# A change to a kernel

A Trainium2 kernel in raw Bass. Each change is traced through the code before it is run; then its result is given, and at the end why.

## The inputs

From the reference program:

~~~python
D_MODEL = 1024
BATCH = 1
SEQ = 128
DEPTH = 1
DEC_BATCH = 1
DEC_SEQ = 512
PAST_LEN = 256
GRID_W = 64
N_HEADS = 8
HEAD_DIM = 64
V_HEAD_DIM = 2 * HEAD_DIM
Q_WIDTH = N_HEADS * 2 * HEAD_DIM
ATTN_WIDTH = N_HEADS * V_HEAD_DIM
ROPE_AXIS_DIM = HEAD_DIM // 2
ROPE_BASE = 10000.0
Q_BLOCK = 128
CHUNK = 128
GMLP_WIDTH = D_MODEL
N_GMLP_GROUPS = 8
GMLP_GROUP_DIM = GMLP_WIDTH // N_GMLP_GROUPS
N_EXPERTS = 16
EC_CAPACITY_FACTOR = 2
D_EXPERT = 2048
IN_WIDTH = 2 * Q_WIDTH + ATTN_WIDTH + 2 * GMLP_WIDTH + 2 * D_MODEL
EPS = 1e-6
kernel_name = "hybrid_diffattn_gmlp_ecmoe_prefix_step"
_drawn_inputs = setup_inputs
def setup_inputs(seed: int = 0) -> dict:
    key = jax.random.key(seed)
    ks = jax.random.split(key, 32)
    f32 = jnp.float32
    nrm = lambda k, shape, s: jax.random.normal(k, shape, f32) * s
    D = D_MODEL
    return {
        'x_prompt': nrm(ks[0], (BATCH, SEQ, D), 1.0),
        'x_sample': nrm(ks[1], (DEC_BATCH, DEC_SEQ, D), 1.0),
        'cache_k': nrm(ks[2], (DEC_BATCH, DEPTH, PAST_LEN, N_HEADS, 2, HEAD_DIM), 1.0),
        'cache_v': nrm(ks[3], (DEC_BATCH, DEPTH, PAST_LEN, N_HEADS, V_HEAD_DIM), 1.0),
        'c': nrm(ks[4], (DEC_BATCH, D), 1.0),
        'c_ctx': nrm(ks[5], (D,), 1.0),
        'w_ada': nrm(ks[6], (DEPTH, D, 6 * D), D ** -0.5),
        'b_ada': nrm(ks[7], (DEPTH, 6 * D), 0.02),
        'norm1_g': 1.0 + nrm(ks[8], (DEPTH, D), 0.02),
        'norm2_g': 1.0 + nrm(ks[9], (DEPTH, D), 0.02),
        'w_in': nrm(ks[10], (DEPTH, D, IN_WIDTH), D ** -0.5),
        'q_norm_g': 1.0 + nrm(ks[11], (DEPTH, HEAD_DIM), 0.02),
        'k_norm_g': 1.0 + nrm(ks[12], (DEPTH, HEAD_DIM), 0.02),
        'lambda_q1': nrm(ks[13], (DEPTH, HEAD_DIM), 0.1),
        'lambda_k1': nrm(ks[14], (DEPTH, HEAD_DIM), 0.1),
        'lambda_q2': nrm(ks[15], (DEPTH, HEAD_DIM), 0.1),
        'lambda_k2': nrm(ks[16], (DEPTH, HEAD_DIM), 0.1),
        'subln_g': 1.0 + nrm(ks[17], (DEPTH, V_HEAD_DIM), 0.02),
        'gmlp_ln_g': 1.0 + nrm(ks[18], (DEPTH, GMLP_WIDTH), 0.02),
        'gmlp_ln_b': nrm(ks[19], (DEPTH, GMLP_WIDTH), 0.02),
        'w_spatial': nrm(ks[20], (DEPTH, N_GMLP_GROUPS, CHUNK, CHUNK), CHUNK ** -0.5),
        'b_spatial': 1.0 + nrm(ks[21], (DEPTH, N_GMLP_GROUPS, CHUNK), 0.02),
        'w_out': nrm(ks[22], (DEPTH, D, D), D ** -0.5),
        'w_router': nrm(ks[23], (DEPTH, D, N_EXPERTS), D ** -0.5),
        'w_gate_e': nrm(ks[24], (DEPTH, N_EXPERTS, D, D_EXPERT), D ** -0.5),
        'w_up_e': nrm(ks[25], (DEPTH, N_EXPERTS, D, D_EXPERT), D ** -0.5),
        'w_down_e': nrm(ks[26], (DEPTH, N_EXPERTS, D_EXPERT, D), D_EXPERT ** -0.5),
    }
def setup_inputs(seed=0):
    import zlib
    import numpy as np
    out = dict(_drawn_inputs(seed))
    spreads = {}
    factors = {'norm1_g': 3.367,
     'norm2_g': 2.952,
     'q_norm_g': 8.0,
     'k_norm_g': 3.112,
     'lambda_q1': 4.781,
     'lambda_k1': 5.044,
     'lambda_q2': 4.768,
     'lambda_k2': 4.994,
     'subln_g': 3.882,
     'gmlp_ln_g': 5.567,
     'gmlp_ln_b': 5.296,
     'b_spatial': 4.607}
    for name, (base, spread) in spreads.items():
        noise = np.random.default_rng([zlib.crc32(name.encode()), seed]).standard_normal(out[name].shape)
        drawn = base * np.exp(spread * noise) if base else spread * noise
        out[name] = __import__('jax').numpy.asarray(drawn.astype(out[name].dtype))
    for name, factor in factors.items():
        out[name] = (out[name] * factor).astype(out[name].dtype)
    return out
~~~

## The kernel

This version passes the check below. Parts that the changes do not touch are left out, as marked.

~~~python
from contextlib import ExitStack
import numpy as np
import concourse.bass as bass
from concourse import mybir
F32 = mybir.dt.float32
F32R = mybir.dt.float32r
U32 = mybir.dt.uint32
ALU = mybir.AluOpType
ACT = mybir.ActivationFunctionType
AX = mybir.AxisListType
P = 128
D = 1024
KT = D // P
LAT = 512
CTX = 128
NL = LAT // P
NT = NL + CTX // P
TOK = LAT + CTX
# ... lines 19 to 21 left out
HD = 64
VD = 128
G = 8
# ... lines 25 to 30 left out
EPS = 1e-6
LAMBDA_INIT = 0.8 - 0.6
CW = 512
CK = 4
NRAW = 3
NRAWX = 3
NRAWE = NRAW + NRAWX
# ... lines 38 to 49 stand in the diff
GATES = [4, 5, 10, 11]
# ... lines 51 to 57 stand in the diff
    before = [m for m in range(n) if RAW_SLOT[m] == RAW_SLOT[n]]
    return before[-1] if before else None
def is_in(kind):
    return kind in COLUMN
def amid(b):
    return b > 4 and b < NB and BLOCKS[b][0] == "ada"
# ... lines 64 to 68 left out
def split_slot(n):
    return SPLIT_SLOT[SPLIT_AT[n]]
def split_before(n):
    before = [m for m in SPLIT[:SPLIT_AT[n]] if split_slot(m) == split_slot(n)]
# ... lines 73 to 75 left out
    for b, (kind, j) in enumerate(BLOCKS[:FIRST_B]):
# ... lines 77 to 81 left out
PIECES = piece_plan()
# ... lines 83 to 90 stand in the diff
STAGE_AT = {s: n for n, s in enumerate(STAGED)}
NSTAGE = 3
# ... lines 93 to 115 left out
TRANSPOSED = [group_qk(0, g) for g in range(GROUPS_QK)]
# ... lines 117 to 145 left out
ORDER = [NL] + list(range(NL))
PLACE = {t: p for p, t in enumerate(ORDER)}
def second_halves():
    first = ORDER[0]
    steps = [("C", 0), ("N", first, 0), ("W", first, 1), ("X", first, 0), ("X", ORDER[1], 0), ("N", first, 1), ("R", first)]
    for p in range(1, NT):
        t, before = ORDER[p], ORDER[p - 1]
# ... lines 153 to 160 left out
    last = ORDER[-1]
# ... lines 162 to 181 left out
    half = HD // 4
# ... lines 183 to 191 left out
    rope = np.stack([a.reshape(NT, P, HD).transpose(1, 0, 2) for a in (cos, sin)], axis=1)
    ident = np.eye(P, dtype=np.float32)
    hilo = np.zeros((P, 2), np.float32)
    for strip in range(4):
        hilo[32 * strip:32 * strip + 2] = np.eye(2, dtype=np.float32)
    pick = np.zeros((P, 12, 2), np.float32)
    for a in range(12):
        pick[a, a] = 1.0
    return {"rope": rope.reshape(P, -1), "ident": ident, "hilo": hilo, "pick": pick.reshape(P, -1)}
def trunk_program(nc, A, O_y, O_ys, O_k, O_v):
    def scratch(name, shape):
        return nc.dram_tensor(name, shape, F32, kind="Internal").ap()
# ... lines 204 to 213 left out
    x_c = A["x_prompt"].rearrange("b p d -> p b d")
# ... lines 215 to 223 left out
    def chunk_source(n):
        kind, j = BLOCKS[n // 2]
        w = {"ada": w_ada, "wo": w_out}.get(kind, w_in)
        c = (COLUMN.get(kind, 0) + j) * CW
        r = (n % 2) * CK * P
        return w[r:r + CK * P, c:c + CW].rearrange("(k p) n -> p k n", p=P)
# ... lines 230 to 234 left out
        half, q = (i - 16) // 4, (i - 16) % 4
# ... lines 236 to 239 left out
    at = [base]
    def place(name, shape, dt=F32, offset=None):
        size = 4 * int(np.prod(shape[1:]))
        o = at[0] if offset is None else offset
        assert o + size <= end, (name, o + size - end)
        if offset is None:
            at[0] += (size + 31) // 32 * 32
        return nc.alloc_sbuf_tensor_at(name, list(shape), dt, offset=o)
# ... lines 248 to 253 stand in the diff
    LOW = at[0]
    ident = place("ident_sb", [P, P])
    cols = place("cols", [P, NROWS])
    mcol = place("mcol", [P, 4, KT, 2])
    amp1 = place("amp1", [P, KT, 2])
    amp2 = place("amp2", [P, KT, 2])
    var = place("var", [P, 40])
    root = place("root", [P, 40])
    rstd = place("rstd", [P, 40])
    newton = place("newton", [P, 40])
    lam = place("lam", [P, 8])
    w_r = place("w_r", [P, KT, E])
    g_sub = place("g_sub", [P, VD])
    KEEP = at[0]
    tab = place("tab", [P, 2, 2, NT, HD])
    gain = place("gain", [P, 2, HD])
    wspT = place("wspT", [P, G, P])
    bstat = place("bstat", [P, NT, 2, 6])
    mv = place("mv", [P, NT, 2])
    hilo = place("hilo_sb", [P, 2])
    pick = place("pick_sb", [P, 12, 2])
    b12 = place("b12", [12, CW])
    cond = place("cond", [P, KT, 32])
    m4 = place("m4", [P, 2, CW])
    grow = place("grow", [2, 2, CW])
    stage = place("stage", [P, NSTAGE, CW])
    WORK = at[0]
# ... lines 281 to 283 left out
    lamv = place("lamv", [P, 4, HD], offset=WORK + 4 * 4 * NT * CW)
    x_in = place("x_in", [P, NT, D], offset=WORK)
    x_junk = place("x_junk", [P, D], offset=WORK + 4 * NT * D)
    rows = place("rows", [NROWS, P], offset=WORK + 4 * NT * D + 4096)
    w_sp = place("w_sp", [P, G, P], offset=WORK + 4 * NT * D + 8192)
# ... lines 289 to 292 left out
    at[0] = base + (NRAW + 2) * SLOT
# ... lines 294 to 297 left out
    at[0] = base + (NRAW + NSPLIT + 2) * SLOT
# ... lines 299 to 302 left out
    at[0] = base + 2 * SLOT
# ... lines 304 to 308 left out
    at[0] = KEEP
# ... lines 310 to 319 left out
    at[0] = WORK - 512
# ... lines 321 to 323 left out
    at[0] = WORK + 4 * NT * D
# ... lines 325 to 338 left out
    at[0] = KEEP + 4 * (3 * NT + 2 * NPAST) * P
# ... lines 340 to 345 left out
    at[0] = KEEP + 4 * (5 * NT + 2 * NPAST) * P + 8 * D
# ... lines 347 to 355 left out
    at[0] = MID
    raw_x = place("raw_x", [P, NRAWX, CK, CW])
# ... lines 358 to 362 left out
    at[0] = KEEP
# ... lines 364 to 373 left out
    gate_c = place("gate_c", [CAP, E])
# ... lines 375 to 381 stand in the diff
        return bank_all[:, i, :]
    with ctx:
        def sem(name):
# ... lines 385 to 397 stand in the diff
        tab_ready, wspT_done, wspT_ready = sems("tab_ready wspT_done wspT_ready")
        sq_free, rstd_ready, swp_ready, qk_ready = sems("sq_free rstd_ready swp_ready qk_ready")
        qk_out = [sem(f"qk_out{i}") for i in range(2)]
        stage_out = [sem(f"stage_out{i}") for i in range(NSTAGE)]
        stage_mul, zn_pre, zn_ready = sems("stage_mul zn_pre zn_ready")
        qk_in, v_in = sem("qk_in"), [sem(f"v_in{i}") for i in range(2)]
        half_done, gate_out, gate_mul = sems("half_done gate_out gate_mul")
# ... lines 405 to 427 left out
        def raw_count(n):
            return 16 * (RAW_SLOT[:n].count(RAW_SLOT[n]) + 1)
        def wait_read(eng, n):
            b = n // 2
            kind, j = BLOCKS[b]
# ... lines 433 to 436 left out
            else:
                eng.wait_ge(piece_done, PIECE_AT[b, NT - 1] + 1)
# ... lines 439 to 442 left out
        def _(sp):
# ... lines 444 to 471 stand in the diff
                c = slice(h * P, h * P + P)
                sp.dma_start(q_h[:, :, :], tiles(q_d)[:, :, c]).then_inc(qk_in, 16)
                sp.dma_start(k_h[:, 0:NPAST], ck[:, :, h, :]).then_inc(qk_in, 16)
                sp.dma_start(k_h[:, NPAST:], tiles(k_d)[:, :, c]).then_inc(qk_in, 16)
            def load_v(h):
                p = h % 2
                if h >= 2:
                    sp.wait_ge(pv_done, NT * (h - 1))
# ... lines 480 to 486 stand in the diff
            sp.wait_ge(sq_free, 4)
# ... lines 488 to 524 left out
            def expert_loads(e, last):
                for i in range(EC):
# ... lines 527 to 529 left out
                    slot = EXPERT_SLOT[j % NRAWE]
                    src = expert_source(e, j) if j < EC else expert_source(e + 1, j - EC)
# ... lines 532 to 540 left out
        def _(act):
            def hi(n):
                act.wait_ge(raw_in[RAW_SLOT[n]], raw_count(n))
# ... lines 544 to 550 stand in the diff
                wait_read(act, SPLIT[i - NSPLIT])
                nc.scalar.activation(w_hi[:, i], raw_slot(slot), ACT.Copy).then_inc(hi_done, 1)
            def ahead(b):
                hi(2 * b + 2)
                hi(2 * b + 3)
# ... lines 556 to 575 stand in the diff
                    n = seen[0]
                    what, which, first, k = TRANSPOSED[n]
                    act.wait_ge(tr_done, n + 1)
                    ps = bank(head_bank(n))
                    if what == "a":
# ... lines 581 to 583 left out
                        nc.scalar.activation(out, ps[:, 0:k * P], ACT.Copy).then_inc(tr_emptied["a"], 1)
                    else:
                        for out, _, src in qk_parts(which, first, ps):
# ... lines 587 to 597 stand in the diff
                    nc.scalar.activation(lam[:, 2:4], lam[:, 0:2], ACT.Exp).then_inc(lam_exps, 1)
# ... lines 599 to 602 left out
                if (kind, j) == ("v", 1):
# ... lines 604 to 624 stand in the diff
                    act.wait_ge(piece_done, n + 1)
                    ps = bank(n % RING)
# ... lines 627 to 774 left out
            def expert(e, first, last):
                for i in range(EC):
# ... lines 777 to 790 left out
                    if not (last and j >= EC):
                        slot = EXPERT_SLOT[j % NRAWE]
# ... lines 793 to 803 left out
        def _(dve):
            chain = [0]
            def link(ins):
                chain[0] += 1
                ins.then_inc(dve_self, 1)
                dve.wait_ge(dve_self, chain[0])
# ... lines 810 to 816 stand in the diff
            def ahead(b):
                lo(2 * b + 2)
                lo(2 * b + 3)
            rooted = [0]
            def ask_root(ins):
                ins.then_inc(var_ready, 1)
            def finish_root(width, signal=None, c=0):
                rooted[0] += 1
                dve.wait_ge(root_done, rooted[0])
                r, t, v = rstd[:, c:c + width], newton[:, c:c + width], var[:, c:c + width]
                link(nc.vector.reciprocal(r, root[:, c:c + width]))
                link(nc.vector.tensor_tensor(t, r, r, ALU.mult))
                link(nc.vector.tensor_tensor(t, t, v, ALU.mult))
                link(nc.vector.tensor_scalar(t, t, -0.5, 1.5, ALU.mult, ALU.add))
                last = nc.vector.tensor_tensor(r, r, t, ALU.mult)
                if signal is None:
                    link(last)
                else:
                    last.then_inc(signal[0], 1)
                    dve.wait_ge(*signal)
# ... lines 837 to 850 stand in the diff
                        dve.wait_ge(grow_out[g % 2], 16)
                    nc.vector.tensor_scalar(grow[:, g % 2, :], bank(7)[0:2, :], 0.5 if g < 2 else 1.0, None, ALU.mult).then_inc(conv_ready, 1)
                else:
# ... lines 854 to 864 stand in the diff
                link(nc.vector.tensor_tensor(o, v, amp.unsqueeze(2).broadcast_to([P, n, P]), ALU.mult))
                return nc.vector.tensor_tensor(o, o, shift.unsqueeze(2).broadcast_to([P, n, P]), ALU.add)
            pending = []
            i_qk = [0]
            def qk_first():
                n = pending[0]
                dve.wait_ge(piece_out_act, emptied_before(PIECE_AT[n, NT - 1] + 1, "act"))
# ... lines 872 to 875 left out
            def qk_rest():
# ... lines 877 to 887 left out
                nc.vector.tensor_tensor(qk_raw[i % 2][:, :, :], qk_raw[i % 2][:, :, :], qk_swp[i % 2][:, :, :], ALU.add).then_inc(qk_ready, 1)
                i_qk[0] += 1
                pending.clear()
            def qk_low(n):
                what, which, first, _ = TRANSPOSED[n]
                dve.wait_ge(qk_hi, of_kind(n + 1, "qk"))
# ... lines 894 to 934 stand in the diff
                        for c in range(2):
                            g = gain[:, i, :].rearrange("p (a s c) -> p a s c", s=2, c=HD // 4)
                            g = g[:, :, ::-1, :] if c else g
                            for t in range(NT):
                                v = tab[:, i, c, t, :].rearrange("p (a s c) -> p a s c", s=2, c=HD // 4)
# ... lines 940 to 945 stand in the diff
                    link(nc.vector.tensor_scalar(lam[:, 5:6], lam[:, 4:5], -1.0, -LAMBDA_INIT, ALU.mult, ALU.add))
                if kind in ("q", "k"):
# ... lines 948 to 977 left out
                if b == SPATIAL_AFTER:
                    for i in range(2 * NT):
                        t, half = i // 2, i % 2
                        n = PIECE_AT["sp", i]
                        dve.wait_ge(piece_done, n + 1)
                        w = ob[:, t, half * CW:(half + 1) * CW].rearrange("p (g c) -> p g c", c=P)
# ... lines 984 to 990 stand in the diff
                dve.wait_ge(exp_done[0], u + 1)
# ... lines 992 to 995 left out
                nc.vector.scalar_tensor_tensor(out=p_0[:, p, 0:nk], in0=p_1[:, p, 0:nk], scalar=rin[:, 1:2], in1=p_0[:, p, 0:nk],
                                               op0=ALU.mult, op1=ALU.add).then_inc(a_done, 1)
# ... lines 998 to 1204 left out
            def expert(e, first, last):
                for i in range(EC):
# ... lines 1207 to 1230 left out
                    if not (last and j >= EC):
                        dve.wait_ge(hi_done, e * EC + (NSP + j + 1))
                        nc.vector.tensor_tensor(w_lo[:, j % NSPLIT], raw_slot(EXPERT_SLOT[j % NRAWE]), w_hi[:, j % NSPLIT],
                                                ALU.subtract).then_inc(lo_done, 1)
# ... lines 1235 to 1238 left out
            expert(E - 1, False, True)
# ... lines 1240 to 1257 stand in the diff
                else:
                    k0 = 4 * (p - KT)
                    h, l = h_hi[:, k0:k0 + 4, LAT:TOK], h_lo[:, k0:k0 + 4, LAT:TOK]
                    src = src.rearrange("p (k t) -> p k t", k=4)
                nc.gpsimd.tensor_tensor(l, src, h, ALU.subtract).then_inc(h_ready, 1)
            def swapped_part(i):
# ... lines 1264 to 1268 left out
                nc.gpsimd.tensor_tensor(v, v, rstd[:, 0:8 * NT].unsqueeze(2).broadcast_to([P, 8 * NT, HD]), ALU.mult).then_inc(pool_self, 1)
                pool.wait_ge(pool_self, i + 1)
                s = tab[:, 1 if i < 2 else 0, 1]
                for t in range(NT):
                    x = w[:, t, :].rearrange("p (s d) -> p s d", d=HD)
                    last = nc.gpsimd.tensor_tensor(x, x, s[:, t, :].unsqueeze(1).broadcast_to([P, 8, HD]), ALU.mult)
# ... lines 1275 to 1281 stand in the diff
                i = {"k": 0, "q": 2}[kind] + j
                pool.wait_ge(qk_ready, i + 1)
                c = j * CW
                src = qk_raw[i % 2]
                pool.dma_start(tiles(k_d if kind == "k" else q_d)[:, :, c:c + CW], src[:, :, :]).then_inc(qk_out[i % 2], 16)
# ... lines 1287 to 1289 left out
            for b in range(4, FIRST_B):
                kind, j = BLOCKS[b]
# ... lines 1292 to 1350 left out
        def _(pe):
            def split3(ps, hi, lo, wh, wl, first, last):
                nc.tensor.matmul(ps, hi, wh, start=first, stop=False)
# ... lines 1354 to 1383 stand in the diff
                    ps = piece(p)
                    for i in range(4):
                        t, k = (i, p) if p < KT else (NL, 4 * (p - KT) + i)
                        last = nc.tensor.transpose(ps[:, i * P:(i + 1) * P], x_in[:, t, k * P:(k + 1) * P], ident[:, :])
                    last.then_inc(piece_done, 1)
# ... lines 1389 to 1409 stand in the diff
                for g in range(4):
                    last = nc.tensor.transpose(bank(6)[:, g * P:(g + 1) * P], w_sp[:, 4 * i + g, :], ident[:, :])
                last.then_inc(wspT_done, 1)
            done = [0]
            def transposes(want):
                while done[0] < want:
                    n = done[0]
                    what, which, first, k = TRANSPOSED[n]
# ... lines 1418 to 1425 left out
                    for i in range(k):
                        m = first + i
                        if what == "a":
                            src = p_0[:, which % NP, m * P:(m + 1) * P]
                        else:
                            src = q_h[:, m, :] if m < NT else k_h[:, m - NT, :]
# ... lines 1432 to 1434 left out
            spatial_transposes(0)
# ... lines 1436 to 1463 stand in the diff
                    for i in range(2 * NT):
# ... lines 1465 to 1701 left out
~~~

## The check

Each version is built for the chip and then run in the instruction-level simulator with its race detector on. The run must end, and the outputs must be finite and agree with the reference within bounds. A version can fail by a data race, a semaphore race, a deadlock, NaN or inf, wrong values, a read of memory that it has not written, or a refusal by the build. The simulator fills memory that was never written with NaN and refuses most reads of bytes that still belong to an earlier tile.

## Change 1, to the kernel above

~~~diff
--- before.py
+++ after.py
@@ -38,12 +38,13 @@
 NR = 6
 NP = 3
 NSPLIT = 4
-BLOCKS = ([("ada", a) for a in range(4)]
+BLOCKS = ([("ada", a) for a in (0, 2, 1, 3)]
           + [("k", 0), ("k", 1), ("ada", 4), ("q", 0), ("ada", 5), ("q", 1), ("ada", 6), ("v", 0), ("ada", 7),
              ("zv", 0), ("ada", 8), ("zv", 1), ("ada", 9), ("v", 1), ("ada", 10), ("zu", 0), ("ada", 11), ("zu", 1),
              ("gb", 0), ("gb", 1), ("ga", 0), ("ga", 1), ("wo", 0), ("wo", 1)])
 COLUMN = {"q": 0, "k": 2, "v": 4, "zu": 6, "zv": 8, "ga": 10, "gb": 12}
 NB = len(BLOCKS)
+ADA_AT = {a: i for i, a in enumerate(j for kind, j in BLOCKS if kind == "ada")}
 FIRST_WO = NB - 2
 PRE = 2 * NB
 EC = 24
@@ -51,7 +52,9 @@
 VEC = {0: 0, 1: 0, 2: 1, 3: 1, 6: 2, 7: 2, 8: 3, 9: 3}
 SPATIAL_AFTER = BLOCKS.index(("v", 1))
 FIRST_B = BLOCKS.index(("gb", 0))
-RAW_SLOT = [n % NRAW if n < 2 * FIRST_B else n % 2 for n in range(PRE)]
+FIRST_K = BLOCKS.index(("k", 0))
+OWN_SLOT = {2 * FIRST_K: NRAWE, 2 * FIRST_K + 1: NRAWE + 1}
+RAW_SLOT = [OWN_SLOT[n] if n in OWN_SLOT else n % NRAW if n < 2 * FIRST_K else (n - 2) % NRAW if n < 2 * FIRST_B else n % 2 for n in range(PRE)]
 EXPERT_SLOT = [2, 0, 1] + list(range(NRAW, NRAWE))
 RAW_BEFORE = [RAW_SLOT.count(s) for s in range(NRAWE)]
 def raw_before(n):
@@ -83,8 +86,12 @@
 PIECE_AT = {(a, i): n for n, (a, i, _) in enumerate(PIECES)}
 RING = 6
 NROWS = 40 + 6 * KT
-ADA_BANK = {0: 6, 1: 5, 2: 4, 3: 3}
-H_CHUNK = {2: 0, 4: 1}
+FIRST_ADA = 4
+K_PIECES = [PIECE_AT[FIRST_K, t] for t in range(NL)]
+def ada_bank(a):
+    return 3 if ADA_AT[a] < FIRST_ADA else 6
+def piece_bank(n):
+    return (2, 6)[n % 2] if n < 2 * NT else n % RING
 def emptied_before(n, who):
     return sum(1 for p in PIECES[:n] if p[2] == who)
 STAGED = [(b, t) for b, (kind, _) in enumerate(BLOCKS) if kind in ("v", "zu") for t in range(NT)]
@@ -248,6 +255,7 @@
     raw = place("raw", [P, NRAW, CK, CW])
     w_hi = place("w_hi", [P, NSPLIT, CK, CW], F32R)
     w_lo = place("w_lo", [P, NSPLIT, CK, CW], F32R)
+    raw_k = place("raw_k", [P, 2, CK, CW], offset=at[0] - 2 * 4 * CK * CW)
     MID = at[0]
     h_hi = place("h_hi", [P, KT, TOK], F32R)
     h_lo = place("h_lo", [P, KT, TOK], F32R)
@@ -375,7 +383,7 @@
     assert at[0] <= WORK
     xg = place("xg", [CAP, D], offset=WORK)
     def raw_slot(i):
-        return raw[:, i] if i < NRAW else raw_x[:, i - NRAW]
+        return raw[:, i] if i < NRAW else raw_x[:, i - NRAW] if i < NRAWE else raw_k[:, i - NRAWE]
     ctx = ExitStack()
     bank_all = nc.alloc_psum_tensor("banks", [P, 8, CW], F32)
     def bank(i):
@@ -385,13 +393,13 @@
             return ctx.enter_context(nc.semaphore(name))
         def sems(names):
             return [sem(n) for n in names.split()]
-        raw_in = [sem(f"raw_in{i}") for i in range(NRAWE)]
+        raw_in = [sem(f"raw_in{i}") for i in range(NRAWE + len(OWN_SLOT))]
         hi_done, lo_done, chunk_read = sems("hi_done lo_done chunk_read")
         dve_self, pool_self = sems("dve_self pool_self")
-        rows_in, const_in, x_load, lam_in, wsp_in, ln_in, wr_in = sems("rows_in const_in x_load lam_in wsp_in ln_in wr_in")
+        rows_in, const_in, x_load, xc_load, lam_in, wsp_in, ln_in, wr_in = sems("rows_in const_in x_load xc_load lam_in wsp_in ln_in wr_in")
         rowsT_done, cols_ready, cond_ready, lam_sums, lam_exps = sems("rowsT_done cols_ready cond_ready lam_sums lam_exps")
         var_ready, log_ready, root_done = sems("var_ready log_ready root_done")
-        ssum_ready, xn_ready, h_hi_ready, h_ready = sems("ssum_ready xn_ready h_hi_ready h_ready")
+        ssum_ready, xn_ready, amp_ready, h_hi_ready, h_ready, k_hi, k_lo = sems("ssum_ready xn_ready amp_ready h_hi_ready h_ready k_hi k_lo")
         ada_done, m4_ready, conv_done, conv_ready = sems("ada_done m4_ready conv_done conv_ready")
         grow_out = [sem(f"grow_out{i}") for i in range(2)]
         piece_done, piece_out_act, piece_out_dve = sems("piece_done piece_out_act piece_out_dve")
@@ -444,28 +452,27 @@
             def load(n):
                 m = raw_before(n)
                 if m is not None and BLOCKS[m // 2][0] == "ada":
-                    sp.wait_ge(ada_done, 2 * BLOCKS[m // 2][1] + m % 2 + 1)
+                    sp.wait_ge(ada_done, 2 * ADA_AT[BLOCKS[m // 2][1]] + m % 2 + 1)
                 elif m is not None:
                     sp.wait_ge(lo_done, SPLIT_AT[m] + 1)
-                sp.dma_start(raw[:, RAW_SLOT[n]], chunk_source(n)).then_inc(raw_in[RAW_SLOT[n]], 16)
+                sp.dma_start(raw_slot(RAW_SLOT[n]), chunk_source(n)).then_inc(raw_in[RAW_SLOT[n]], 16)
             def load_expert(i):
                 slot = EXPERT_SLOT[i]
                 sp.dma_start(raw_slot(slot), expert_source(0, i)).then_inc(raw_in[slot], 16)
-            for i, name in enumerate(["c", "c_ctx", "norm1_g", "norm2_g"]):
-                v = A[name]
-                flat = v.rearrange("(k p) -> k p", p=P) if len(v.shape) == 1 else v.rearrange("z (k p) -> (z k) p", p=P)
-                sp.dma_start(rows[8 * i:8 * i + 8, :], flat).then_inc(rows_in, 16)
-            sp.dma_start(rows[32:40, :], A["b_spatial"].rearrange("z g p -> (z g) p")).then_inc(rows_in, 16)
-            sp.dma_start(rows[40:NROWS, :], A["b_ada"].rearrange("z (k p) -> (z k) p", p=P)).then_inc(rows_in, 16)
-            sp.dma_start(ident[:, :], A["ident"]).then_inc(rows_in, 16)
-            load(0)
-            load(1)
             sp.dma_start(x_in[:, 0:NL, :], x_l).then_inc(x_load, 16)
-            load(2)
-            sp.dma_start(x_in[:, NL:NT, :], x_c).then_inc(x_load, 16)
-            sp.dma_start(hilo[:, :], A["hilo"]).then_inc(const_in, 16)
-            sp.dma_start(pick[:, :, :].rearrange("p a b -> p (a b)"), A["pick"]).then_inc(const_in, 16)
-            sp.dma_start(b12[:, :], A["b_ada"].rearrange("z (a n) -> (z a) n", n=CW)).then_inc(const_in, 16)
+            for n in range(NRAW):
+                load(n)
+            sp.dma_start(x_in[:, NL:NT, :], x_c).then_inc(xc_load, 16)
+            for n in (3, 2 * FIRST_K, 4, 5, 2 * FIRST_K + 1, 6, 7):
+                load(n)
+            for i, name in enumerate(["lambda_q1", "lambda_k1", "lambda_q2", "lambda_k2"]):
+                sp.dma_start(lamv[:, i, :], A[name].broadcast_to([P, HD])).then_inc(lam_in, 16)
+            sp.dma_start(g_sub[:, :], A["subln_g"].broadcast_to([P, VD])).then_inc(lam_in, 16)
+            for i, name in enumerate(["q_norm_g", "k_norm_g"]):
+                sp.dma_start(tab[:, i, :, :, :].rearrange("p a t d -> p (a t d)"), A["rope"]).then_inc(lam_in, 16)
+                sp.dma_start(gain[:, i, :], A[name].broadcast_to([P, HD])).then_inc(lam_in, 16)
+            sp.dma_start(w_sp[:, :, :], A["w_spatial"].rearrange("z g p q -> p (z g) q")).then_inc(wsp_in, 16)
+            sp.dma_start(w_r[:, :, :], A["w_router"].rearrange("z (k p) e -> p (z k) e", p=P)).then_inc(wr_in, 16)
             def load_qk(h):
                 if h >= 1:
                     sp.wait_ge(tr_done, transposed_upto("qk", h - 1))
@@ -480,7 +487,7 @@
                 c = slice(h * P, h * P + P)
                 sp.dma_start(v_h[p][:, 0:NPAST], cv[:, :, h, :]).then_inc(v_in[p], 16)
                 sp.dma_start(v_h[p][:, NPAST:], tiles(v_d)[:, :, c]).then_inc(v_in[p], 16)
-            for n in range(NRAW, 2 * FIRST_B + 2):
+            for n in range(2 * FIRST_K + 2, 2 * FIRST_B + 2):
                 load(n)
             sp.wait_ge(qk_out[0], 48)
             sp.wait_ge(qk_out[1], 48)
@@ -544,7 +551,7 @@
                 before = split_before(n)
                 if before is not None:
                     wait_read(act, before)
-                nc.scalar.activation(w_hi[:, split_slot(n)], raw[:, RAW_SLOT[n]], ACT.Copy).then_inc(hi_done, 1)
+                nc.scalar.activation(w_hi[:, split_slot(n)], raw_slot(RAW_SLOT[n]), ACT.Copy).then_inc(hi_done, 1)
             def hi_expert(i):
                 slot = EXPERT_SLOT[i]
                 act.wait_ge(raw_in[slot], 16 * (RAW_BEFORE[slot] + 1))
@@ -556,20 +563,61 @@
             def take_root(n, width, c=0):
                 act.wait_ge(var_ready, n + 1)
                 nc.scalar.activation(root[:, c:c + width], var[:, c:c + width], ACT.Sqrt).then_inc(root_done, 1)
+            for i, name in enumerate(["c", "c_ctx", "norm1_g", "norm2_g"]):
+                v = A[name]
+                flat = v.rearrange("(k p) -> k p", p=P) if len(v.shape) == 1 else v.rearrange("z (k p) -> (z k) p", p=P)
+                act.dma_start(rows[8 * i:8 * i + 8, :], flat).then_inc(rows_in, 16)
+            act.dma_start(rows[32:40, :], A["b_spatial"].rearrange("z g p -> (z g) p")).then_inc(rows_in, 16)
+            act.dma_start(rows[40:NROWS, :], A["b_ada"].rearrange("z (k p) -> (z k) p", p=P)).then_inc(rows_in, 16)
+            act.dma_start(ident[:, :], A["ident"]).then_inc(rows_in, 16)
+            act.dma_start(hilo[:, :], A["hilo"]).then_inc(const_in, 16)
+            act.dma_start(pick[:, :, :].rearrange("p a b -> p (a b)"), A["pick"]).then_inc(const_in, 16)
+            act.dma_start(b12[:, :], A["b_ada"].rearrange("z (a n) -> (z a) n", n=CW)).then_inc(const_in, 16)
             act.wait_ge(cols_ready, 1)
             nc.scalar.activation(cond[:, :, 0:2], cols[:, 0:16].rearrange("p (a k) -> p k a", k=KT), ACT.Silu).then_inc(cond_ready, 1)
-            def take_ada(j):
-                act.wait_ge(ada_done, 2 * j + 2)
-                if j >= 2:
-                    act.wait_ge(conv_done, j - 1)
-                nc.scalar.activation(m4[:, j % 2, :], bank(ADA_BANK.get(j, 6)), ACT.Copy).then_inc(m4_ready, 1)
-            take_ada(0)
-            act.wait_ge(x_load, 32)
-            for t in range(NT):
+            def take_ada(a):
+                i = ADA_AT[a]
+                act.wait_ge(ada_done, 2 * i + 2)
+                if i >= 2:
+                    act.wait_ge(conv_done, i - 1)
+                nc.scalar.activation(m4[:, i % 2, :], bank(ada_bank(a)), ACT.Copy).then_inc(m4_ready, 1)
+            def square(t):
                 if t >= 1:
                     act.wait_ge(ssum_ready, t)
                 nc.scalar.activation(x_junk[:, :], x_in[:, t, :], ACT.Square, accum_out=newton[:, t:t + 1]).then_inc(ssum_ready, 1)
-            take_root(0, NT)
+            def hidden_hi(p):
+                if p < KT:
+                    if p % CK == 0:
+                        act.wait_ge(amp_ready, p // CK + 1)
+                    act.wait_ge(piece_done, p + 1)
+                    nc.scalar.activation(h_hi[:, p, 0:LAT], bank(piece_bank(p)), ACT.Identity, scale=amp1[:, p, 0:1],
+                                         bias=mcol[:, 0, p, 0:1]).then_inc(h_hi_ready, 1)
+                else:
+                    k0 = 4 * (p - KT)
+                    act.wait_ge(piece_out_dve, p + 1)
+                    nc.scalar.activation(h_hi[:, k0:k0 + 4, LAT:TOK], stage[:, p % NSTAGE, :].rearrange("p (k t) -> p k t", k=4),
+                                         ACT.Copy).then_inc(h_hi_ready, 1)
+            act.wait_ge(x_load, 16)
+            for t in range(NL):
+                square(t)
+            take_root(0, NL)
+            take_ada(0)
+            act.wait_ge(xc_load, 16)
+            square(NL)
+            take_root(1, 1, NL)
+            take_ada(2)
+            n = 2 * FIRST_K
+            act.wait_ge(raw_in[RAW_SLOT[n]], raw_count(n))
+            for k in range(CK):
+                nc.scalar.activation(w_hi[:, split_slot(n), k], raw_slot(RAW_SLOT[n])[:, k], ACT.Copy).then_inc(*((k_hi, 1) if k < CK - 1 else (hi_done, 1)))
+            for p in range(3):
+                hidden_hi(p)
+            hi(n + 1)
+            hidden_hi(3)
+            take_ada(1)
+            take_ada(3)
+            for p in range(4, 2 * NT):
+                hidden_hi(p)
             seen = [0]
             def copy_out(want):
                 while seen[0] < want:
@@ -587,11 +635,11 @@
                             last = nc.scalar.activation(out, src, ACT.Copy)
                         last.then_inc(qk_hi, 1)
                     seen[0] += 1
-            roots = [1]
+            roots = [2]
             qk_pending = []
-            for b in range(FIRST_B):
+            for b in range(FIRST_K, FIRST_B):
                 kind, j = BLOCKS[b]
-                if b >= 4 and kind != "ada" and not amid(b + 1):
+                if kind != "ada" and not amid(b + 1):
                     ahead(b)
                 if b == 4:
                     act.wait_ge(lam_sums, 1)
@@ -604,21 +652,7 @@
                     take_root(roots[0], NT)
                     roots[0] += 1
                 if kind == "ada":
-                    if j >= 1:
-                        take_ada(j)
-                    if j == 3:
-                        for p in range(2 * NT):
-                            act.wait_ge(piece_out_dve, p + 1)
-                            src = stage[:, p % NSTAGE, :]
-                            if p < KT:
-                                out = h_hi[:, p, 0:LAT]
-                            else:
-                                k0 = 4 * (p - KT)
-                                out = h_hi[:, k0:k0 + 4, LAT:TOK]
-                                src = src.rearrange("p (k t) -> p k t", k=4)
-                            nc.scalar.activation(out, src, ACT.Copy).then_inc(h_hi_ready, 1)
-                            if p in H_CHUNK:
-                                hi(2 * b + 2 + H_CHUNK[p])
+                    take_ada(j)
                     continue
                 for t in range(NT):
                     n = PIECE_AT[b, t]
@@ -810,7 +844,7 @@
             def lo(n):
                 dve.wait_ge(hi_done, SPLIT_AT[n] + 1)
                 slot = split_slot(n)
-                nc.vector.tensor_tensor(w_lo[:, slot], raw[:, RAW_SLOT[n]], w_hi[:, slot], ALU.subtract).then_inc(lo_done, 1)
+                nc.vector.tensor_tensor(w_lo[:, slot], raw_slot(RAW_SLOT[n]), w_hi[:, slot], ALU.subtract).then_inc(lo_done, 1)
             def lo_expert(i):
                 dve.wait_ge(hi_done, NSP + i + 1)
                 nc.vector.tensor_tensor(w_lo[:, i], raw_slot(EXPERT_SLOT[i]), w_hi[:, i], ALU.subtract).then_inc(lo_done, 1)
@@ -837,14 +871,9 @@
             link(nc.vector.memset(cond[:, :, :], 0.0))
             dve.wait_ge(rowsT_done, 1)
             nc.vector.tensor_copy(cols[:, :], bank(7)[:, 0:NROWS]).then_inc(cols_ready, 1)
-            dve.wait_ge(ssum_ready, NT)
-            ask_root(nc.vector.tensor_scalar(var[:, 0:NT], newton[:, 0:NT], 1.0 / D, EPS, ALU.mult, ALU.add))
-            dve.wait_ge(var_ready, 1)
-            finish_root(NT)
-            for t in range(NT):
-                nc.vector.tensor_scalar(x_in[:, t, :], x_in[:, t, :], rstd[:, t:t + 1], None, ALU.mult).then_inc(xn_ready, 1)
             def conv(a):
-                dve.wait_ge(conv_done, a + 1)
+                i = ADA_AT[a]
+                dve.wait_ge(conv_done, i + 1)
                 if a in GATES:
                     g = GATES.index(a)
                     if g >= 2:
@@ -854,11 +883,11 @@
                     bias = cols[:, 40 + 4 * a:44 + 4 * a].unsqueeze(2).broadcast_to([P, 4, 2])
                     nc.vector.tensor_tensor(mcol[:, VEC[a], 4 * (a % 2):4 * (a % 2) + 4, :], bank(7)[:, 0:8].rearrange("p (k c) -> p k c", c=2),
                                             bias, ALU.add).then_inc(conv_ready, 1)
-                dve.wait_ge(conv_ready, a + 1)
-            def amplitude(out, vec, first):
-                g = cols[:, first:first + KT].unsqueeze(2).broadcast_to([P, KT, 2])
-                link(nc.vector.scalar_tensor_tensor(out=out[:, :, :], in0=mcol[:, vec, :, :], scalar=1.0, in1=g,
-                                                    op0=ALU.add, op1=ALU.mult))
+                dve.wait_ge(conv_ready, i + 1)
+            def amplitude(out, vec, first, k0, k1):
+                g = cols[:, first + k0:first + k1].unsqueeze(2).broadcast_to([P, k1 - k0, 2])
+                return nc.vector.scalar_tensor_tensor(out=out[:, k0:k1, :], in0=mcol[:, vec, k0:k1, :], scalar=1.0, in1=g,
+                                                      op0=ALU.add, op1=ALU.mult)
             def modulated(out, ps, k, n, amp, shift):
                 v = ps.rearrange("p (k t) -> p k t", k=n)
                 o = out.rearrange("p (k t) -> p k t", k=n)
@@ -894,41 +923,64 @@
                 for hi, out, src in qk_parts(which, first, bank(head_bank(n))):
                     last = nc.vector.tensor_tensor(out, src, hi, ALU.subtract)
                 last.then_inc(tr_emptied["qk"], 1)
-            for b in range(FIRST_B):
+            def normed(tiles):
+                t0, t1 = tiles[0], tiles[-1] + 1
+                dve.wait_ge(ssum_ready, t1)
+                nc.vector.tensor_scalar(var[:, t0:t1], newton[:, t0:t1], 1.0 / D, EPS, ALU.mult, ALU.add).then_inc(var_ready, 1)
+                dve.wait_ge(var_ready, rooted[0] + 1)
+                finish_root(t1 - t0, None, t0)
+                for t in tiles:
+                    nc.vector.tensor_scalar(x_in[:, t, :], x_in[:, t, :], rstd[:, t:t + 1], None, ALU.mult).then_inc(xn_ready, 1)
+            def hidden(p):
+                dve.wait_ge(piece_done, p + 1)
+                if p >= NSTAGE:
+                    dve.wait_ge(h_ready, p - NSTAGE + 1)
+                if p < KT:
+                    last = nc.vector.tensor_scalar(stage[:, p % NSTAGE, :], bank(piece_bank(p)), amp1[:, p, 0:1], mcol[:, 0, p, 0:1], ALU.mult, ALU.add)
+                else:
+                    k0 = 4 * (p - KT)
+                    last = modulated(stage[:, p % NSTAGE, :], bank(piece_bank(p)), k0, 4, amp1[:, k0:k0 + 4, 1], mcol[:, 0, k0:k0 + 4, 1])
+                last.then_inc(piece_out_dve, 1)
+            def first_lo(k):
+                n = 2 * FIRST_K
+                dve.wait_ge(*((k_hi, k + 1) if k < CK - 1 else (hi_done, 1)))
+                nc.vector.tensor_tensor(w_lo[:, split_slot(n), k], raw_slot(RAW_SLOT[n])[:, k], w_hi[:, split_slot(n), k],
+                                        ALU.subtract).then_inc(*((k_lo, 1) if k < CK - 1 else (lo_done, 1)))
+            normed(range(NL))
+            conv(0)
+            normed([NL])
+            conv(2)
+            amplitude(amp1, 1, 16, 0, CK).then_inc(amp_ready, 1)
+            dve.wait_ge(amp_ready, 1)
+            first_lo(0)
+            hidden(0)
+            first_lo(1)
+            hidden(1)
+            first_lo(2)
+            first_lo(3)
+            hidden(2)
+            lo(2 * FIRST_K + 1)
+            hidden(3)
+            conv(1)
+            conv(3)
+            amplitude(amp1, 1, 16, CK, KT).then_inc(amp_ready, 1)
+            dve.wait_ge(amp_ready, 2)
+            for p in range(4, 2 * NT):
+                hidden(p)
+            dve.wait_ge(lam_in, 16 * 9)
+            for i in range(2):
+                link(nc.vector.tensor_tensor(lamv[:, 2 * i, :], lamv[:, 2 * i, :], lamv[:, 2 * i + 1, :], ALU.mult))
+            nc.vector.tensor_reduce(lam[:, 0:2], lamv[:, :, :].rearrange("p (a b) d -> p a b d", b=2)[:, :, 0, :], axis=AX.X,
+                                    op=ALU.add).then_inc(lam_sums, 1)
+            for b in range(FIRST_K, FIRST_B):
                 kind, j = BLOCKS[b]
                 if pending:
                     qk_first()
-                if b >= 4 and kind != "ada" and not amid(b + 1):
+                if kind != "ada" and not amid(b + 1):
                     ahead(b)
                 if pending:
                     qk_rest()
-                if kind == "ada" and b < 4:
-                    if j >= 1:
-                        conv(j - 1)
-                    if j == 3:
-                        conv(3)
-                        amplitude(amp1, 1, 16)
-                        for p in range(2 * NT):
-                            dve.wait_ge(piece_done, p + 1)
-                            if p >= NSTAGE:
-                                dve.wait_ge(h_ready, p - NSTAGE + 1)
-                            if p < KT:
-                                last = nc.vector.tensor_scalar(stage[:, p % NSTAGE, :], bank(p % RING), amp1[:, p, 0:1], mcol[:, 0, p, 0:1],
-                                                               ALU.mult, ALU.add)
-                            else:
-                                k0 = 4 * (p - KT)
-                                last = modulated(stage[:, p % NSTAGE, :], bank(p % RING), k0, 4, amp1[:, k0:k0 + 4, 1], mcol[:, 0, k0:k0 + 4, 1])
-                            last.then_inc(piece_out_dve, 1)
-                            if p in H_CHUNK:
-                                lo(2 * b + 2 + H_CHUNK[p])
-                        dve.wait_ge(lam_in, 16 * 9)
-                        for i in range(2):
-                            link(nc.vector.tensor_tensor(lamv[:, 2 * i, :], lamv[:, 2 * i, :], lamv[:, 2 * i + 1, :], ALU.mult))
-                        nc.vector.tensor_reduce(lam[:, 0:2], lamv[:, :, :].rearrange("p (a b) d -> p a b d", b=2)[:, :, 0, :], axis=AX.X,
-                                                op=ALU.add).then_inc(lam_sums, 1)
-                        for i in range(2):
-                            dve.wait_ge(wspT_done, i + 1)
-                            nc.vector.tensor_copy(wspT[:, 4 * i:4 * i + 4, :].rearrange("p g q -> p (g q)"), bank(6)[:, :]).then_inc(wspT_ready, 1)
+                if kind == "ada":
                     continue
                 if b == 4:
                     for i in range(2):
@@ -940,6 +992,9 @@
                                 nc.vector.tensor_tensor(v, v, g, ALU.mult)
                     nc.vector.tensor_scalar(g_sub[:, :], g_sub[:, :], 1.0 - LAMBDA_INIT, None, ALU.mult).then_inc(tab_ready, 1)
                     dve.wait_ge(tab_ready, 1)
+                    for i in range(2):
+                        dve.wait_ge(wspT_done, i + 1)
+                        nc.vector.tensor_copy(wspT[:, 4 * i:4 * i + 4, :].rearrange("p g q -> p (g q)"), bank(6)[:, :]).then_inc(wspT_ready, 1)
                 if b == 5:
                     dve.wait_ge(lam_exps, 1)
                     link(nc.vector.tensor_tensor(lam[:, 4:5], lam[:, 2:3], lam[:, 3:4], ALU.subtract))
@@ -984,7 +1039,7 @@
                         bias = cols[:, 32 + 4 * half:36 + 4 * half].unsqueeze(2).broadcast_to([P, 4, P])
                         nc.vector.tensor_tensor(w, bank(n % RING).rearrange("p (g c) -> p g c", c=P), bias, ALU.add).then_inc(piece_out_dve, 1)
                     dve.wait_ge(piece_out_dve, emptied_before(PIECE_AT["sp", 2 * NT - 1] + 1, "dve"))
-            amplitude(amp2, 3, 24)
+            link(amplitude(amp2, 3, 24, 0, KT))
             def combine(u):
                 p, nk = u % NP, unit_keys(u)[1] * P
                 rin = rinv[:, u % NR, :]
@@ -1240,18 +1295,9 @@
             gated_output(E - 1, 1, False)
         @block.gpsimd
         def _(pool):
-            pool.wait_ge(ada_done, 3)
-            for i, name in enumerate(["lambda_q1", "lambda_k1", "lambda_q2", "lambda_k2"]):
-                pool.dma_start(lamv[:, i, :], A[name].broadcast_to([P, HD])).then_inc(lam_in, 16)
-            pool.dma_start(g_sub[:, :], A["subln_g"].broadcast_to([P, VD])).then_inc(lam_in, 16)
-            pool.dma_start(w_sp[:, :, :], A["w_spatial"].rearrange("z g p q -> p (z g) q")).then_inc(wsp_in, 16)
-            pool.wait_ge(ada_done, 6)
-            for i, name in enumerate(["q_norm_g", "k_norm_g"]):
-                pool.dma_start(tab[:, i, :, :, :].rearrange("p a t d -> p (a t d)"), A["rope"]).then_inc(lam_in, 16)
-                pool.dma_start(gain[:, i, :], A[name].broadcast_to([P, HD])).then_inc(lam_in, 16)
-            pool.dma_start(w_r[:, :, :], A["w_router"].rearrange("z (k p) e -> p (z k) e", p=P)).then_inc(wr_in, 16)
             for p in range(2 * NT):
                 pool.wait_ge(h_hi_ready, p + 1)
+                pool.wait_ge(piece_out_dve, p + 1)
                 src = stage[:, p % NSTAGE, :]
                 if p < KT:
                     h, l = h_hi[:, p, 0:LAT], h_lo[:, p, 0:LAT]
@@ -1275,7 +1321,7 @@
                 last.then_inc(swp_ready, 1)
             def gate_store(g):
                 a = GATES[g]
-                pool.wait_ge(conv_ready, a + 1)
+                pool.wait_ge(conv_ready, ADA_AT[a] + 1)
                 pool.dma_start(gate_d[:, g // 2, (g % 2) * CW:(g % 2 + 1) * CW], grow[:, g % 2, :]).then_inc(grow_out[g % 2], 16)
             def qk_store(which):
                 kind, j = which
@@ -1354,30 +1400,41 @@
                 nc.tensor.matmul(ps, lo, wh, start=False, stop=False)
                 return nc.tensor.matmul(ps, hi, wl, start=False, stop=last)
             def piece(n):
-                if n >= RING:
+                if n < 2 * NT:
+                    if n >= 2:
+                        pe.wait_ge(piece_out_dve, n - 1)
+                        pe.wait_ge(h_hi_ready, n - 1)
+                elif n == K_PIECES[-1] + 1:
+                    pe.wait_ge(piece_out_dve, 2 * NT - 1)
+                elif n > K_PIECES[-1] + 2:
                     who = PIECES[n - RING][2]
                     pe.wait_ge(piece_out_act if who == "act" else piece_out_dve, emptied_before(n - RING + 1, who))
-                return bank(n % RING)
-            def ada(a, b):
-                if a >= len(ADA_BANK):
-                    pe.wait_ge(m4_ready, a)
-                out = bank(ADA_BANK.get(a, 6))
-                for n in (2 * b, 2 * b + 1):
-                    pe.wait_ge(raw_in[RAW_SLOT[n]], raw_count(n))
-                    for k in range(CK):
-                        last = nc.tensor.matmul(out[32 * k:32 * k + 32, :], cond[:, (n % 2) * CK + k, :], raw[:, RAW_SLOT[n], k, :],
-                                                start=(n % 2 == 0), stop=(n % 2 == 1))
-                    last.then_inc(ada_done, 1)
+                return bank(piece_bank(n))
+            def ada_half(a, half):
+                i = ADA_AT[a]
+                if half == 0 and i >= 1 and i != FIRST_ADA:
+                    pe.wait_ge(m4_ready, i)
+                out = bank(ada_bank(a))
+                n = 2 * BLOCKS.index(("ada", a)) + half
+                pe.wait_ge(raw_in[RAW_SLOT[n]], raw_count(n))
+                for k in range(CK):
+                    last = nc.tensor.matmul(out[32 * k:32 * k + 32, :], cond[:, half * CK + k, :], raw[:, RAW_SLOT[n], k, :],
+                                            start=(half == 0), stop=(half == 1))
+                last.then_inc(ada_done, 1)
+            def ada(a):
+                for half in range(2):
+                    ada_half(a, half)
             def conv(a):
-                pe.wait_ge(m4_ready, a + 1)
-                if a >= 1:
-                    pe.wait_ge(conv_ready, a)
+                i = ADA_AT[a]
+                pe.wait_ge(m4_ready, i + 1)
+                if i >= 1:
+                    pe.wait_ge(conv_ready, i)
                 if a in GATES:
-                    nc.tensor.matmul(bank(7)[0:2, :], hilo[:, :], m4[:, a % 2, :], start=True, stop=False)
+                    nc.tensor.matmul(bank(7)[0:2, :], hilo[:, :], m4[:, i % 2, :], start=True, stop=False)
                     last = nc.tensor.matmul(bank(7)[0:2, :], pick[0:12, a, :], b12[:, :], start=False, stop=True)
                 else:
                     for k in range(4):
-                        last = nc.tensor.matmul(bank(7)[:, 2 * k:2 * k + 2], m4[:, a % 2, k * P:(k + 1) * P], hilo[:, :], start=True, stop=True)
+                        last = nc.tensor.matmul(bank(7)[:, 2 * k:2 * k + 2], m4[:, i % 2, k * P:(k + 1) * P], hilo[:, :], start=True, stop=True)
                 last.then_inc(conv_done, 1)
             def token_pieces(lo_, hi_):
                 for p in range(lo_, hi_):
@@ -1389,21 +1446,47 @@
             pe.wait_ge(rows_in, 112)
             nc.tensor.transpose(bank(7)[:, 0:NROWS], rows[:, :], ident[0:NROWS, 0:NROWS]).then_inc(rowsT_done, 1)
             pe.wait_ge(cond_ready, 1)
-            ada(0, 0)
-            ada(1, 1)
+            ada(0)
             pe.wait_ge(const_in, 48)
             conv(0)
-            ada(2, 2)
+            pe.wait_ge(xn_ready, NL)
+            token_pieces(0, 1)
+            ada(2)
+            token_pieces(1, 2)
+            conv(2)
+            def first_products(kk, tiles):
+                n = 2 * FIRST_K + kk // CK
+                if tiles[0] == 0:
+                    pe.wait_ge(*((k_lo, kk + 1) if kk < CK - 1 else (lo_done, kk // CK + 1)))
+                    pe.wait_ge(h_ready, kk + 1)
+                for t in tiles:
+                    last = split3(bank(piece_bank(K_PIECES[t])), h_hi[:, kk, t * P:(t + 1) * P], h_lo[:, kk, t * P:(t + 1) * P],
+                                  w_hi[:, split_slot(n), kk % CK, :], w_lo[:, split_slot(n), kk % CK, :], kk == 0, kk == KT - 1)
+                    if kk == KT - 1:
+                        last.then_inc(piece_done, 1)
+            first_products(0, range(NL))
+            token_pieces(2, 3)
+            first_products(1, range(NL))
+            token_pieces(3, 4)
+            ada(1)
+            first_products(2, range(NL))
+            ada(3)
+            conv(1)
+            first_products(3, range(2))
+            conv(3)
+            first_products(3, range(2, NL))
+            token_pieces(4, 6)
+            first_products(4, range(NL))
+            token_pieces(6, 7)
+            first_products(5, range(NL))
+            token_pieces(7, 8)
+            first_products(6, range(NL))
             pe.wait_ge(xn_ready, NT)
-            token_pieces(0, 3)
-            conv(1)
-            ada(3, 3)
-            conv(2)
-            conv(3)
-            token_pieces(3, 2 * NT)
+            token_pieces(8, 2 * NT)
+            first_products(7, range(NL))
             def spatial_transposes(i):
                 if i == 0:
-                    pe.wait_ge(m4_ready, 4)
+                    pe.wait_ge(piece_out_dve, 2 * NT)
                     pe.wait_ge(wsp_in, 16)
                 else:
                     pe.wait_ge(wspT_ready, 1)
@@ -1436,28 +1519,26 @@
             for b in range(4, FIRST_B):
                 kind, j = BLOCKS[b]
                 if not amid(b):
-                    for t in range(NT):
+                    for t in range(NL if b == FIRST_K else 0, NT):
                         ps = piece(PIECE_AT[b, t])
                         for n in (2 * b, 2 * b + 1):
                             if t == 0:
                                 pe.wait_ge(lo_done, SPLIT_AT[n] + 1)
                             for k in range(CK):
                                 kk = (n % 2) * CK + k
-                                if b == 4 and t == 0:
-                                    pe.wait_ge(h_ready, kk + 1)
-                                if b == 4 and t == NL and kk == 0:
+                                if b == FIRST_K and t == NL and kk == 0:
                                     pe.wait_ge(h_ready, 2 * NT)
                                 last = split3(ps, h_hi[:, kk, t * P:(t + 1) * P], h_lo[:, kk, t * P:(t + 1) * P],
                                               w_hi[:, split_slot(n), k, :], w_lo[:, split_slot(n), k, :], kk == 0, kk == KT - 1)
                         last.then_inc(piece_done, 1)
-                        if b == 4 and t == 0:
+                        if b == FIRST_K and t == NL:
                             spatial_transposes(1)
-                        if b == 4 and t == 1:
+                        if b == FIRST_K + 1 and t == 0:
                             pe.wait_ge(wspT_ready, 2)
                         if t == 0 and BLOCKS[b - 1][0] == "ada" and b > 4:
                             conv(BLOCKS[b - 1][1])
                         if t == AMID_TILE and amid(b + 1):
-                            ada(BLOCKS[b + 1][1], b + 1)
+                            ada(BLOCKS[b + 1][1])
                         if b == FIRST_B - 1 and 1 <= t <= GROUPS_QK:
                             transposes(t)
                 if b == SPATIAL_AFTER:
~~~

### Trace

Step 1. Hunks in order.
- BLOCKS: ada order becomes 0,2,1,3; `ADA_AT` gives the ordinal.
- RAW_SLOT: chunks 8 and 9 get slots 6 and 7; chunks 10 to 43 use `(n - 2) % NRAW`.
- `ADA_BANK` gives way to `ada_bank` (3, then 6); token pieces alternate banks 2 and 6; `K_PIECES` is new.
- `raw_k` overlays the last two slots of `w_lo`; `raw_slot` reaches it; `raw_in` grows to 8.
- Semaphores `xc_load`, `amp_ready`, `k_hi`, `k_lo` are new.
- SP: loads reordered; lambda, table and router loads arrive from Pool; row and constant loads move to ACT.
- ACT: squares and roots split 4+1; `hidden_hi` reads PSUM for p<8; first k chunk split by quarter.
- DVE: `normed`, `hidden`, `first_lo`, halved `amplitude`; wspT copies move into b==4.
- Pool: old loads removed, `piece_out_dve` wait added.
- PE: new `piece` waits, `ada_half`, `first_products`, spatial transposes moved.

Step 2. Slots. RAW_SLOT starts 0,1,2,0,1,2,0,1, then 6,7, then 2,0,1. load(3) waits `ada_done` 1; load(4) waits 2; load(5), after chunk 2 of ada 2 (ordinal 1), waits 3; load(6) waits 4, load(7) 5, load(10) 6, load(11) 7, load(12) 8. Chunks 8 and 9 have no predecessor. PE increments in order 0,2,1,3, the ADA_AT order. Each wait names the true reader.

Step 3. The tail of the slots. FIRST_B is 22, so chunk 41 is in slot 0, 42 in 1, 43 in 2; load(44) waits for lo of 41 and load(45) for lo of 42. Formerly load(45) waited for lo of 43. Slot 2 now holds chunk 43, and `load_expert(0)` writes slot 2 with no wait of its own. The place it is called is left out; any `load(46)` before it waits for lo of 44, which follows lo of 43 on DVE. This stays a small open doubt. `RAW_BEFORE` recomputes the counts for `hi_expert`.

Step 4. `raw_k`: a slot is 4*4*512 = 8192 bytes, so raw_k[0] and [1] are exactly w_lo[2] and [3]. Do chunks 8 and 9 use split slots 0 and 1? The SPLIT_SLOT line is left out. If so, w_lo[2] is first written by lo(10), after `hi_done` 3 (ACT finished with both) and after first_lo and lo(9) on the same DVE queue. The Trainium skill describes VectorE as strict FIFO, and after these earlier reads, before lo(10), DVE waits for its own later increments of `conv_ready` (conv(1), conv(3)) and `amp_ready` 2, which cover them. No unordered overwrite appears.

Step 5. Counts. rows_in: 4+1+1+1 = 7 DMAs, 112. const_in: 3, 48. lam_in: 4+1+4 = 9, 144. x_load 16, xc_load 16. `roots = [2]` matches two `normed` calls: var_ready 1 and 2, root_done 1 and 2. newton columns 0:4 are DVE scratch while ACT writes column 4; disjoint.

Step 6. Does the front deadlock? ACT: squares 0..3, root, take_ada(0). PE: ada(0), conv(0), xn_ready 4, token 0, ada(2) with m4_ready 1, token 1, conv(2) with conv_ready 1. DVE: normed, conv(0), normed([4]), conv(2), amplitude, first_lo(0). ACT's four quarters raise k_hi to 3, then hi_done to 1. first_products(0) needs k_lo 1 and h_ready 1; Pool gives the latter from hidden_hi(0) and hidden(0). Token 2 needs piece_out_dve 1 and h_hi_ready 1.

Middle: ada(1) has ordinal 2 and needs m4_ready 2. first_products(2) needs h_ready 3, met by hidden(2). ada(3) needs m4_ready 3 from take_ada(1), which follows hi(9) and hidden_hi(3) on ACT. conv(3) needs conv_ready 3 from DVE conv(1). Last: first_products(4) needs lo_done 2 and h_ready 5; token 9 needs piece_out_dve 8; first_products(7) needs h_ready 8. Every supplier is reachable.

Step 7. piece_done order: tokens 0..9 finish before kk==7 increments for pieces 10..13, and piece 14 comes after. Consumers waiting `n + 1` see the right piece.

Step 8. Banks. Pieces 10..13 sit in 4,5,0,1, open across other work, and no token, ada or conv output uses these. Piece 14 takes bank 2: piece_out_dve 9 covers token 8, and ACT's last PSUM read there, token 6, was covered by token 8's h_hi_ready 7. Piece 15 takes bank 3 without a wait; PE already waited m4_ready 4 in conv(3). Bank 6 goes to spatial_transposes(0) after piece_out_dve 10. ada(4) uses bank 6 after wspT_ready 2 at b=5, t=0.

Step 9. Do ACT and DVE meet in a bank? hidden_hi(0) reads bank 2 after `piece_done` 1; `hidden(0)` reads bank 2 after the same count; nothing orders the two. The Trainium skill's PSUM page says ScalarE-read against VectorE-read on one bank and quadrant raises PSUM_COLLISION on the chip. Both are reads of finished data, so no byte has an unordered writer. The check runs in the simulator, and whether its detector flags two reads is not printed. The finding is a real chip hazard and the main risk.

Step 10. Values. h_hi is func(scale*x+bias) rounded to F32R; stage is the fp32 value from DVE; Pool waits for both and takes stage - h_hi, so a different last rounding is absorbed. For p>=8 ACT reads stage after piece_out_dve p+1. Stage reuse waits `h_ready, p - NSTAGE + 1`. amp1 and mcol halves 0:4 come from ada 2 and 0, 4:8 from 3 and 1, each before its amp_ready.

Step 11. Moved reads. w_sp's second half is read after piece 14. w_sp lies at WORK+28672..32768. If the left-out lines put qk_swp after two 10240-byte qk_raw buffers, the half read late is in qk_swp[1], needed first for k1. DVE's b==4 body waits wspT_done 2 before its b=5 work. x_in bytes are reused only after piece_done 11, past all token transposes. lamv at WORK+40960 is clear of x_in, rows and w_sp.

Step 12. Waits, counts, banks and aliases close on the printed lines. Two doubts remain: the paired reads of step 9, ranked first, and the unseen guard before `load_expert(0)`. The riskiest new access, raw_k over w_lo[2:4], is closed by `dve.wait_ge(hi_done, SPLIT_AT[n] + 1)` and DVE's waits on its own `conv_ready` and `amp_ready`. The forecast is a pass, with a bank conflict the likeliest failure.

Verdict before the run: it passes the check (chance of passing: 64 in 100).

### Result

The version failed with a data race.

~~~text
PsumBankConflict: PSUM bank conflict (core 0): DVE READ(banks) and the earlier Activation READ(banks) both use PSUM bank 2, partitions 0-31, and nothing orders them: the earlier instruction is Activation instruction #25 and engine DVE is only synchronized with Activation instructions through #21.
Prior Instruction I-685 : ACT Activation wait:S[piece_done]>=1 out=[dt.float32r@h_hi_53_set:[[5120, 128], [1, 512]]] in=[dt.float32@banks_set+1024:[[4096, 128], [1, 512]], dt.float32@mcol_57_set:[[64, 128], [1, 1]], dt.float32@amp1_58_set:[[16, 128], [1, 1]], 0] func=ActivationFunctionType.Identity  update:S[h_hi_ready]++1
Current Instruction I-2177 : DVE TensorScalarPtr wait:S[piece_done]>=1 out=[dt.float32@stage_78_set:[[1536, 128], [1, 512]]] in=[dt.float32@banks_set+1024:[[4096, 128], [1, 512]], dt.float32@amp1_58_set:[[16, 128], [1, 1]], dt.float32@mcol_57_set:[[64, 128], [1, 1]]] op0=AluOpType.mult reverse0=False op1=AluOpType.add reverse1=False apply_transpose=False is_tensor_scalar_addr=False is_scalar_tensor_tensor=False is_tensor_tensor_scan=False negate_second_output=False  update:S[piece_out_dve]++1
~~~

## Trying a fix

Step 9 found this fault: Activation I-685 is `hidden_hi(0)`, DVE I-2177 `hidden(0)`; both wait only `piece_done` 1 and read bank 2. DVE knows ACT through #21, not #25. A wait in `hidden` for `h_hi_ready` `p + 1` orders all eight pairs, on banks 2 and 6.

~~~diff
--- before.py
+++ after.py
@@ -937,4 +937,5 @@
                     dve.wait_ge(h_ready, p - NSTAGE + 1)
                 if p < KT:
+                    dve.wait_ge(h_hi_ready, p + 1)
                     last = nc.vector.tensor_scalar(stage[:, p % NSTAGE, :], bank(piece_bank(p)), amp1[:, p, 0:1], mcol[:, 0, p, 0:1], ALU.mult, ALU.add)
                 else:
~~~

Each DVE read of pieces 0 to 7 now follows the ACT read of that bank. No cycle appears: `hidden_hi(p)` there waits only for `amp_ready` and `piece_done`, and the `take_ada` calls before `hidden_hi(4)` need nothing past `hidden(3)`. Pieces 8 and 9 keep the opposite order, with only DVE reading PSUM. No count or space changes. The remaining risk is a second fault hidden by the first, such as the slot 2 guard doubted in step 3. Chance of passing: 82 in 100.

The patched version passed the check.

The run confirms that the order between the two reads was what the check found missing, and that no deadlock or second fault shows in the simulator; the patched version was not run on a chip. The added wait cures the fault and keeps the rest of the change. It gives up the overlap of the paired reads for pieces 0 to 7. No run tested the slot 2 order alone.

## Why change 1 failed

The rule that decides the case is on the Trainium skill's PSUM page: two different engines may not access one PSUM bank and quadrant together, even when both only read. Before the change VectorE alone read the token pieces in PSUM, and ScalarE took `stage` after `piece_out_dve`. If the reads overlapped on a chip, they would raise PSUM_COLLISION and mostly return wrong data, as the same page measured for such pairs.

The trace in hindsight. Step 9 found the exact pair and bank and rightly called it a real chip hazard. Its "Both are reads of finished data, so no byte has an unordered writer" is true, but the PSUM page that it cites counts reads against reads, so the absence of a writer does not clear the pair, and the check reported it as a data race.

Step 12 rightly ranked the conflict first, but its claim that the banks close is false, and it still forecast a pass. Step 10 is right about the values, but the Pool waits that it names order Pool, not ACT against DVE.

The counts recheck: FIRST_B is 22, load(10) to load(12) wait 6, 7 and 8, and the banks of step 8 stand. Step 3 has one slip, without effect on the result: chunk 41 is the second half of ada 11 (block 20), so load(44) waits for `ada_done` 24, not for lo of 41. Step 3's doubt about `load_expert(0)` and slot 2 concerns lines that the patched version leaves alone, and it passed the check with them.

To carry over. When a change lets two engines access one PSUM bank and quadrant, reads included, look for waits that order the two accesses, directly or through another engine; a shared wait on the matmul or transpose that filled the bank does not order two readers, and two reads of one bank and quadrant still conflict.
